# A change to a kernel

A Trainium2 kernel in raw Bass. Each change is traced through the code before it is run; then its result is given, and at the end why.

## The inputs

From the reference program:

~~~python
D_MODEL = 1024
BATCH = 1
SEQ = 512
DEPTH = 2
DEC_BATCH = 1
DEC_SEQ = 32
PAST_LEN = 128
CHUNK = 64
N_MIXERS = 2
N_POOL_LAYERS = (DEPTH + 1) // 2
N_ATTN_LAYERS = DEPTH // 2
POOL_WINDOWS = (2, 4, 8, 16)
N_POOL_GROUPS = 4
POOL_GROUP = D_MODEL // N_POOL_GROUPS
POOL_HIST = max(POOL_WINDOWS) - 1
N_HEADS = 16
HEAD_DIM = D_MODEL // N_HEADS
LEFT_CHUNKS = 8
BAND_CHUNKS = LEFT_CHUNKS + 1
REL_MAX = 256
N_REL = CHUNK + REL_MAX
N_GROUPS = 4
EXPERTS_PER_GROUP = 8
N_EXPERTS = N_GROUPS * EXPERTS_PER_GROUP
TOP_K = 2
D_EXPERT = D_MODEL // 2
MOE_BLOCK = 128
EPS = 1e-6
kernel_name = "streaming_pool_bandattn_hmoe"
f32 = jnp.float32
_drawn_inputs = setup_inputs
def setup_inputs(seed: int = 0) -> dict:
    key = jax.random.key(seed)
    ks = jax.random.split(key, 24)
    def nrm(k, shape, scale):
        return scale * jax.random.normal(k, shape, f32)
    kv_keep = min(LEFT_CHUNKS * CHUNK, PAST_LEN)
    return {
        "x_prompt": nrm(ks[0], (BATCH, SEQ, D_MODEL), 1.0),
        "x_sample": nrm(ks[1], (DEC_BATCH, DEC_SEQ, D_MODEL), 1.0),
        "cache_pool": nrm(ks[2], (N_POOL_LAYERS, DEC_BATCH, POOL_HIST, D_MODEL), 1.0),
        "cache_k": nrm(ks[3], (N_ATTN_LAYERS, DEC_BATCH, kv_keep, N_HEADS, HEAD_DIM), 1.0),
        "cache_v": nrm(ks[4], (N_ATTN_LAYERS, DEC_BATCH, kv_keep, N_HEADS, HEAD_DIM), 1.0),
        "norm_mix": 1.0 + nrm(ks[5], (DEPTH, D_MODEL), 0.02),
        "norm_ffn": 1.0 + nrm(ks[6], (DEPTH, D_MODEL), 0.02),
        "pool_w": nrm(ks[7], (N_POOL_LAYERS, N_POOL_GROUPS, POOL_GROUP, POOL_GROUP), POOL_GROUP ** -0.5),
        "pool_scale": 0.3 + nrm(ks[8], (N_POOL_LAYERS, D_MODEL), 0.05),
        "attn_w_qkv": nrm(ks[9], (N_ATTN_LAYERS, D_MODEL, 3 * D_MODEL), D_MODEL ** -0.5),
        "attn_w_o": nrm(ks[10], (N_ATTN_LAYERS, D_MODEL, D_MODEL), D_MODEL ** -0.5),
        "attn_q_gain": 1.0 + nrm(ks[11], (N_ATTN_LAYERS, HEAD_DIM), 0.02),
        "attn_k_gain": 1.0 + nrm(ks[12], (N_ATTN_LAYERS, HEAD_DIM), 0.02),
        "attn_rel_bias": nrm(ks[13], (N_ATTN_LAYERS, N_HEADS, N_REL), 0.1),
        "moe_w_r1": nrm(ks[14], (DEPTH, D_MODEL, N_GROUPS), D_MODEL ** -0.5),
        "moe_b_r1": nrm(ks[15], (DEPTH, N_GROUPS), 0.01),
        "moe_w_r2": nrm(ks[16], (DEPTH, N_GROUPS, D_MODEL, EXPERTS_PER_GROUP), D_MODEL ** -0.5),
        "moe_b_r2": nrm(ks[17], (DEPTH, N_GROUPS, EXPERTS_PER_GROUP), 0.01),
        "moe_w_gate": nrm(ks[18], (DEPTH, N_EXPERTS, D_MODEL, D_EXPERT), D_MODEL ** -0.5),
        "moe_w_up": nrm(ks[19], (DEPTH, N_EXPERTS, D_MODEL, D_EXPERT), D_MODEL ** -0.5),
        "moe_w_down": nrm(ks[20], (DEPTH, N_EXPERTS, D_EXPERT, D_MODEL), D_EXPERT ** -0.5),
    }
def setup_inputs(seed=0):
    import zlib
    import numpy as np
    out = dict(_drawn_inputs(seed))
    spreads = {}
    factors = {'attn_q_gain': 6.623, 'attn_k_gain': 3.13, 'moe_b_r1': 3.589, 'attn_rel_bias': 2.718}
    for name, (base, spread) in spreads.items():
        noise = np.random.default_rng([zlib.crc32(name.encode()), seed]).standard_normal(out[name].shape)
        drawn = base * np.exp(spread * noise) if base else spread * noise
        out[name] = __import__('jax').numpy.asarray(drawn.astype(out[name].dtype))
    for name, factor in factors.items():
        out[name] = (out[name] * factor).astype(out[name].dtype)
    return out
~~~

## The kernel

This version passes the check below. Parts that the changes do not touch are left out, as marked.

~~~python
from contextlib import ExitStack
import numpy as np
import concourse.bass as bass
from concourse import mybir
P = 128
F32 = mybir.dt.float32
F32R = mybir.dt.float32r
I32 = mybir.dt.int32
ALU = mybir.AluOpType
ACT = mybir.ActivationFunctionType
AX = mybir.AxisListType
EPS = 1e-6
POOL_WINDOWS = (2, 4, 8, 16)
HIST = max(POOL_WINDOWS) - 1
HALO = 16
BLK = 64
NEG = -1e30
PAD = 4096.0
CHUNK = 64
REL_MAX = 256
def shape_constants(T, NT, NB, NEXP, EPG, NG):
    cols, parts = {}, []
    SS = T - (NT - 1) * P
    def put(name, a):
        a = np.asarray(a, np.float32)
        if a.ndim == 1:
            a = np.broadcast_to(a, (P, a.size))
        a = a.reshape(P, -1)
        at = sum(x.shape[1] for x in parts)
        cols[name] = (at, a.shape[1])
        parts.append(a)
    p = np.arange(P)
    put("ident", np.eye(P))
    put("flip", np.eye(P)[::-1])
    put("before", p[:, None] < p[None, :])
    put("ones", np.ones((P, P)))
    put("fold", p[:, None] % SS == np.arange(SS)[None, :])
    d = p[None, :] - p[:, None]
    bands = []
    for g, w in enumerate(POOL_WINDOWS):
        inside = (d >= 0) & (d < w)
        bands += [inside / np.float32(w) - np.eye(P),
# ... lines 43 to 55 left out
    slot = np.arange(BLK)
# ... lines 57 to 64 left out
def encoder(nc, A, O, cols):
    S, D = A["x_prompt"].shape[1:]
    SS = A["x_sample"].shape[1]
    T = S + SS
    NT = -(-T // P)
    ROWS = [P] * (NT - 1) + [SS]
    assert S == (NT - 1) * P and SS == 32 and T == S + SS
    KT = D // P
    NH, HD = A["cache_k"].shape[3:]
    PAIRS = NH // 2
    KEEP = A["cache_k"].shape[2]
    L, NEXP, _, FE = A["moe_w_gate"].shape
    FT = FE // P
    NG = A["moe_w_r1"].shape[2]
    EPG = A["moe_w_r2"].shape[3]
    NR = NG + NEXP
    OVF = (2 * T - 1) // BLK
    NB = NEXP + OVF
# ... lines 83 to 85 left out
    SLOTS = 3
    QUARTERS = 4
    SLOT = KT * 512
# ... lines 89 to 94 left out
    with ctx:
        def sb(name, shape, dt=F32):
            return ctx.enter_context(nc.sbuf_tensor(name, shape, dt))
        def sem(name):
            return ctx.enter_context(nc.semaphore(name))
        def per_layer(name):
            return [sem(f"{name}_{l}") for l in range(L)]
        ring = sb("ring", [P, SLOTS, SLOT])
        pair_at = -(-nc.sbuf_base // 32) * 32
        pair = sb("pair", [P, 2, SLOT])
# ... lines 105 to 110 stand in the diff
        hT_hi = nc.alloc_sbuf_tensor_at("hT_hi", [P, KT, S], F32R, offset=third_at)
        hT_lo = nc.alloc_sbuf_tensor_at("hT_lo", [P, KT, S], F32R, offset=third_at + 4 * KT * S)
# ... lines 113 to 121 stand in the diff
        rstd = sb("rstd", [P, 4, NT])
        spare = sb("spare", [P, 2])
        idx_gather = sb("idx_gather", [BLK, NB], I32)
        idx_scatter = sb("idx_scatter", [BLK, NB], I32)
        slot_gate = sb("slot_gate", [BLK, NB])
        ovf_expert = sb("ovf_expert", [1, OVF], I32)
        ovf_count = sb("ovf_count", [1, 1], I32)
        gcol = [sb(f"gcol{u}", [BLK, 1], I32) for u in range(2)]
        scol = [sb(f"scol{u}", [BLK, 1], I32) for u in range(2)]
        ps = ctx.enter_context(nc.psum_tensor("ps", [P, 8, 512], F32))
        def const(name, rows=P):
            at, n = cols[name]
            return cst[0:rows, at:at + n]
        ident = const("ident")
# ... lines 136 to 144 left out
        at = NT * D
        BUFFERS = 3
        gate_slots = [ring[:, 0, :], pair[:, 0, :], third_pair[:, 0, 0:SLOT]]
        up_slots = [ring[:, 1, :], pair[:, 1, :], third_pair[:, 1, 0:SLOT]]
# ... lines 149 to 159 left out
            "p (c n) -> p c n", c=2 * len(POOL_WINDOWS))
        y_tmp = qk_flat[:, 3 * D + 2 * PW * len(POOL_WINDOWS):4 * D + 2 * PW * len(POOL_WINDOWS)]
# ... lines 162 to 167 stand in the diff
            flat = nat[:, :] if where == "nat" else qk_flat
            a = flat[:, taken[where]:taken[where] + n]
            taken[where] += n
            assert taken[where] <= (NT * D if where == "nat" else 2 * KT * T), where
            names = "abcd"[:len(shape)]
# ... lines 173 to 178 stand in the diff
            r[name] = scratch("nat", NT)
        for name in ("gate", "exp", "step", "slot", "blk", "away"):
# ... lines 181 to 197 stand in the diff
        LOGIT_COLS = 104
        rw_all = sb("rw", [P, KT * NR + LOGIT_COLS - NR])
# ... lines 200 to 222 left out
        HEADS_A_GROUP = P // SS
# ... lines 224 to 235 left out
        consts_in = sem("consts_in")
# ... lines 237 to 243 left out
        gate_in = [sem(f"gate_in{s}") for s in range(BUFFERS)]
        up_in = [sem(f"up_in{s}") for s in range(BUFFERS)]
# ... lines 246 to 257 left out
        rows_out = sem("rows_out")
# ... lines 259 to 265 left out
        route_exp_in = sem("route_exp_in")
        route_exp = sem("route_exp")
# ... lines 268 to 274 stand in the diff
        scol_set = per_layer("scol_set")
        gathered = [[sem(f"gathered{l}_{u}") for u in range(2)] for l in range(L)]
# ... lines 277 to 282 left out
        gu_ps = sem("gu_ps")
# ... lines 284 to 311 left out
        k_out = [sem(f"k_out{i}") for i in range(NT)]
        v_out = sem("v_out")
# ... lines 314 to 321 left out
        s_ps = sem("s_ps")
# ... lines 323 to 334 left out
        wg = A["moe_w_gate"].rearrange("l e (p k) f -> (l e) p (k f)", k=KT)
        wu = A["moe_w_up"].rearrange("l e (p k) f -> (l e) p (k f)", k=KT)
# ... lines 337 to 349 left out
        def f32(a):
            return a.bitcast(F32)
# ... lines 352 to 359 left out
        XT_BANK, GU_BANK, HT_BANK, Y_BANK = 0, 1, 2, 3
        S_BANK, PT_BANK, OT_BANK, WO_BANK = 0, 4, 6, 7
# ... lines 362 to 368 stand in the diff
        OT_GROUP = 4
# ... lines 370 to 382 left out
        LAG = 3
        def products_at(t):
            slot = t - PAIRS - LAG
# ... lines 386 to 394 left out
        def stat(t, k, n=1):
            at = 8 * (t % 4) + k
# ... lines 397 to 408 left out
        def _(sp):
# ... lines 410 to 416 left out
            sp.dma_start(band_w, A["pool_w"][0].rearrange("g (k p) n -> p (g k) n", p=P)).then_inc(pool_maps_in, 16)
            load_x(2)
            sp.dma_start(pool_scale, A["pool_scale"][0:1, :].broadcast_to((P, D))).then_inc(pool_scale_in, 16)
            load_x(3)
            load_x(4)
            sp.dma_start(pool_h[SS:SS + HIST, NT - 1, :], A["cache_pool"][0, 0]).then_inc(hist_in, 16)
            def weights(w, e):
                return w[bass.ds(e, 1)].rearrange("e p n -> (e p) n")
            def load_gate(l, b, s):
                sp.dma_start(gate_slots[s], weights(wg, b + l * NEXP)).then_inc(gate_in[s], 16)
            def load_up(l, b, s):
                sp.dma_start(up_slots[s], weights(wu, b + l * NEXP)).then_inc(up_in[s], 16)
            def load_down(l, b, s):
                sp.dma_start(down_slots[s], weights(wd, b + l * NEXP)).then_inc(down_in[s], 16)
            def load_rows(l):
                sp.wait_ge(rows_scattered, l + 1)
                for i in range(NT):
# ... lines 434 to 436 left out
                    sp.dma_start(yc[i % len(yc)][0:n, :], yb_dram[l][2 * i * P:2 * (i * P + n), :].rearrange(
# ... lines 438 to 443 stand in the diff
                load_down(l, 0, 0)
                if l == 0:
                    load_gate(l, 1, 1)
                    load_up(l, 1, 1)
                    sp.wait_ge(hT_ps, NT)
# ... lines 449 to 455 stand in the diff
                    sp.wait_ge(xn_stored[l], 16 * NT)
# ... lines 457 to 468 stand in the diff
                    load_up(l, b, s % BUFFERS)
                    sp.wait_ge(y_ps, turn * BUFFERS + (l * NEXP + s - 3))
                    load_down(l, b - 1, (s - 1) % BUFFERS)
# ... lines 472 to 478 left out
                with sp.If(n_ovf > 0):
                    sp.wait_ge(y_ps, l * NEXP + NEXP)
                    with sp.Fori(0, n_ovf) as j:
                        e = sp.value_load(ovf_expert[0:1, bass.ds(j, 1)], min_val=0, max_val=NEXP - 1)
                        sp.dma_start(gate_slots[0], weights(wg, e + l * NEXP)).then_inc(o_piece_in[l], 16)
                        sp.dma_start(up_slots[0], weights(wu, e + l * NEXP)).then_inc(o_piece_in[l], 16)
                        sp.dma_start(down_slots[0], weights(wd, e + l * NEXP)).then_inc(o_piece_in[l], 16)
                        sp.wait_ge(o_pe[l], j * 4 + 4)
                        sp.sem_inc(wait_carrier, 1)
                if l == 0:
                    for j in range(QKV_PIECES):
                        if j < 2:
                            sp.wait_ge(gu_ps, NEXP - 1)
# ... lines 492 to 497 left out
                        to = ring[:, j % SLOTS, :].rearrange("p (k e) -> p k e", k=KT)
                        sp.dma_start(to, wqkv[:, :, j * 512:(j + 1) * 512]).then_inc(piece_in[j % SLOTS], 16)
                    sp.wait_ge(quarters_used, QUARTERS * QKV_PIECES)
                    for k in range(KT):
                        sp.wait_ge(s_ps, k + 2)
# ... lines 503 to 508 stand in the diff
                pool.dma_start(rw_groups, A["moe_w_r1"][l].rearrange("(p k) g -> p (k g)", k=KT)).then_inc(router_in[l], 16)
                for g in range(NG):
                    pool.dma_start(rw_experts[:, g, :],
                                   A["moe_w_r2"][l, g].rearrange("(p k) e -> p (k e)", k=KT)).then_inc(router_in[l], 16)
                pool.dma_start(r["bias"][:, 0:NG], A["moe_b_r1"][l:l + 1, :].broadcast_to((P, NG))).then_inc(router_in[l], 16)
                pool.dma_start(r["bias"][:, NG:NR], A["moe_b_r2"][l:l + 1].rearrange("o g e -> o (g e)").broadcast_to((P, NEXP))).then_inc(router_in[l], 16)
            def gather(l, j, v, half, stage):
                if stage >= 2:
                    pool.wait_ge(gathered[l][v], half * 16)
                if stage == 2:
                    pool.wait_ge(table_sb, l + 1)
                if stage >= 2:
                    pool.tensor_copy(gcol[v][:, :], idx_gather[:, bass.ds(j, 1)]).then_inc(gcol_set[l], 1)
                    pool.wait_ge(xT_ps[l], j - 1)
                pool.wait_ge(gcol_set[l], j + 1)
                pool.sem_inc(wait_carrier, 1)
                pool.indirect_dma_start(
                    out=xg[v], out_offset=None, in_=xn_dram[l],
                    in_offset=bass.IndirectOffsetOnAxis(ap=gcol[v][:, :], axis=0),
                    bounds_check=XROWS - 1, oob_is_err=False).then_inc(gathered[l][v], 16)
# ... lines 529 to 540 left out
            def experts(l):
# ... lines 542 to 559 left out
                with pool.If(n_ovf > 0):
# ... lines 561 to 564 left out
                    with pool.Fori(0, n_ovf) as j:
                        pool.tensor_copy(gcol[0][:, :], idx_gather[:, bass.ds(j + NEXP, 1)]).then_inc(o_col[l], 1)
                        pool.tensor_copy(scol[0][:, :], idx_scatter[:, bass.ds(j + NEXP, 1)]).then_inc(o_col[l], 1)
# ... lines 568 to 584 left out
            def pack_router(l):
                pool.wait_ge(router_in[l], 16 * (NG + 3))
                pool.tensor_copy(rw[:, :, 0:NG], rw_groups.rearrange("p (k g) -> p k g", k=KT))
# ... lines 588 to 593 stand in the diff
            pack_router(0)
            experts(0)
# ... lines 596 to 598 left out
            for m in range(units):
                j, i = divmod(m, NT)
                n = ROWS[i]
                if m == 0:
                    pool.wait_ge(qk_gain_in, 32)
                    pool.tensor_scalar(qk_gain[:, 0, :], qk_gain[:, 0, :], float(HD) ** -0.5, None,
                                       ALU.mult).then_inc(gain_scaled, 1)
# ... lines 606 to 609 left out
                pool.tensor_tensor(v, v, g, ALU.mult).then_inc(q_gained, 1)
# ... lines 611 to 640 left out
            pool.dma_start(v_cache, A["cache_v"][0, 0].rearrange("t h d -> t (h d)")).then_inc(v_cache_in, 16)
# ... lines 642 to 646 left out
            for u in range(BIASES, PAIRS * TILES):
                load_bias(u)
# ... lines 649 to 658 stand in the diff
            def link(ins):
                own[0] += 1
                ins.then_inc(act_own, 1)
                act.wait_ge(act_own, own[0])
            def root_mean_square(ph, i, out):
                n = ROWS[i]
                link(act.activation(out, x[0:n, i, :], ACT.Square, accum_out=ssq[0:n, ph, i:i + 1]))
                act.activation(std[0:n, ph, i:i + 1], ssq[0:n, ph, i:i + 1], ACT.Sqrt,
                               bias=const("eps", n), scale=1.0 / D).then_inc(std_ready, 1)
            def split_att(j, quarters=range(QUARTERS)):
                for q in quarters:
                    act.wait_ge(piece_in[j % SLOTS], 16 * (j // SLOTS + 1))
                    if j == 0:
                        act.wait_ge(gu_ps, NEXP)
# ... lines 673 to 749 left out
            def hidT_out(l, b):
                act.wait_ge(hidT_ps[l], b + 1)
                act.activation(hidT[:, :], ps[:, HT_BANK, 0:FT * BLK], ACT.Copy).then_inc(hidT_sb[l], 1)
# ... lines 753 to 757 left out
            def experts(l):
                xT_out(l, 0, 0)
                def body(b, par, half, stage):
# ... lines 761 to 764 left out
                    act.wait_ge(gu_ps, b + (l * NEXP + 1))
# ... lines 766 to 768 left out
                    if stage < NEXP - 1:
                        xT_out(l, b + 1, 1 - par)
                blocks(act, body)
# ... lines 772 to 777 stand in the diff
                        act.wait_ge(o_pe[l], j * 4 + 1)
                        act.activation(xT[:, 0, :], ps[:, XT_BANK, :], ACT.Copy).then_inc(o_act[l], 1)
# ... lines 780 to 782 left out
                        act.activation(hidT[:, :], ps[:, HT_BANK, 0:FT * BLK], ACT.Copy).then_inc(o_act[l], 1)
# ... lines 784 to 788 left out
            for k in range(2):
                src = A["attn_q_gain" if k == 0 else "attn_k_gain"]
                act.dma_start(qk_gain[:, k, :], src[0:1, :].broadcast_to((P, HD))).then_inc(qk_gain_in, 16)
# ... lines 792 to 864 left out
            def weights(t):
                n = unit_keys(t)
                for hd in range(unit_heads(t)):
                    act.wait_ge(s_biased, heads_through(t - 1) + hd + 1)
                    p = p_sb[t % 4][hd][:, 0:n]
                    act.activation(p, p, ACT.Exp, scale=-1.0, bias=stat(t, hd),
                                   accum_out=stat(t, 2 + hd)).then_inc(p_ready, 1)
            def pT_out(t):
# ... lines 873 to 875 left out
                to = pT_sb[t % 2][0]
# ... lines 877 to 934 left out
        def _(dve):
            own = [0]
            def link(ins):
                own[0] += 1
                ins.then_inc(dve_own, 1)
                dve.wait_ge(dve_own, own[0])
# ... lines 941 to 996 left out
            def bc(a, shape, axis):
                return a.unsqueeze(axis).broadcast_to(shape)
            def route(l):
# ... lines 1000 to 1047 left out
                for k in range(2):
                    a4 = r[f"a{k}"].unsqueeze(2).broadcast_to((P, NT, NG, EPG))
# ... lines 1050 to 1083 stand in the diff
                link(V.reduce_sum(r["step"], ts, AX.X))
                link(V.scalar_tensor_tensor(out=r["blk"], in0=off, scalar=float(NEXP - 1), in1=r["step"],
                                            op0=ALU.add, op1=ALU.add))
                V.scalar_tensor_tensor(out=r["slot"], in0=r["step"], scalar=-float(BLK), in1=pos,
                                       op0=ALU.mult, op1=ALU.add)
                link(V.tensor_tensor(r["away"], r["exp"], r["blk"], ALU.subtract))
# ... lines 1090 to 1126 stand in the diff
                    dve.wait_ge(scattered[l][v], half * 16)
                V.tensor_copy(yb[v][:, 0:512], ps[0:BLK, Y_BANK, :]).then_inc(y_lo[l], 1)
            def gated(j):
                return V.scalar_tensor_tensor(out=hidden, in0=silu, scalar=slot_gate[:, bass.ds(j, 1)],
                                              in1=ps[0:BLK, GU_BANK, :], op0=ALU.mult, op1=ALU.mult)
            def experts(l):
                def body(b, par, half, stage):
# ... lines 1134 to 1140 stand in the diff
                y_out(l, NEXP - 2, 0, NEXP // 2 - 1, NEXP - 2)
                y_out(l, NEXP - 1, 1, NEXP // 2 - 1, NEXP - 1)
                n_ovf = dve.value_load(ovf_count[0:1, 0:1], min_val=0, max_val=OVF)
# ... lines 1144 to 1149 left out
            def combine(l, i):
                n = ROWS[i]
                rows = yc[i % len(yc)]
                dve.wait_ge(yc_in[i], 16 * (l + 1))
                link(V.tensor_tensor(rows[0:n, 0:D], rows[0:n, 0:D], rows[0:n, D:2 * D], ALU.add))
                V.tensor_tensor(x[0:n, i, :], x[0:n, i, :], rows[0:n, 0:D], ALU.add).then_inc(x_done[l], 1)
# ... lines 1156 to 1266 left out
        def _(pe):
            mm = nc.tensor.matmul
            def keep_busy(n, bank, rows, cols):
                for _ in range(n):
                    mm(ps[:, bank, :], rows, cols, start=True, stop=True, skip_group_check=True)
# ... lines 1272 to 1275 left out
            def transposes(ph, i):
                n = ROWS[i]
                at = turn(ph, i)
                pe.wait_ge(h_ready, ph * NT + at + 1)
                behind = 1 if ph == 2 else 2
                if at >= behind:
                    pe.wait_ge(hT_hi_sb, (ph - 1) * NT + at - behind + 1)
                    pe.wait_ge(hT_sb, (ph - 1) * NT + at - behind + 1)
                b = transposed_bank(ph, i)
                row = rows_h[0:n, i, :] if ph == 2 else route_row(i)
                src = row.rearrange("p (c k) -> p k c", k=KT)
                for k in range(KT):
                    last = nc.tensor.transpose(ps[:, b + k // 4, 128 * (k % 4):128 * (k % 4) + n],
                                               src[:, k, :], ident[0:n, 0:n])
                last.then_inc(hT_ps, 1)
            pe.wait_ge(spare_set, 2)
            keep_busy(6, 0, xT_flat[:, 0:P], xT_flat[:, 0:512])
            pe.wait_ge(consts_in, 16)
            some = cst[:, 0:512]
            pe.wait_ge(bands_in, 16)
            def deltas(i):
                n = ROWS[i]
                pe.wait_ge(h_ready, i + 1)
                if i >= 2:
# ... lines 1300 to 1305 left out
                for c in range(KT):
                    g = c * P // PW
                    at = slice(c * P, (c + 1) * P)
                    out = ps[:, 2 * (i % 2) + c // 4, 128 * (c % 4):128 * (c % 4) + n]
                    if i == NT - 1:
                        rows = SS + HIST
# ... lines 1312 to 1338 left out
            def route(l):
                ph = 1 + 2 * l
                def logits(i):
# ... lines 1342 to 1344 left out
                    bank, at = LOGIT_BANKS[l] + (i == NT - 1), i % (NT - 1) * LOGIT_COLS
# ... lines 1346 to 1368 left out
                    logits(NT - 1)
# ... lines 1370 to 1399 stand in the diff
                    last = mm(ps[0:BLK, GU_BANK, :], rows, up[:, at], start=(k == 0), stop=(k == KT - 1))
                return last
            def down(slot):
                for k in range(FT):
                    rows = hidT[:, k * BLK:(k + 1) * BLK]
                    at = k * D
# ... lines 1406 to 1413 left out
            def experts(l):
# ... lines 1415 to 1428 left out
                def body(b, par, half, s, turn, stage):
                    if stage:
                        transpose_hidden(b - 1, stage - 1)
# ... lines 1432 to 1450 stand in the diff
                with pe.Fori(0, turns) as it:
                    for b in range(BLOCKS_PEELED, BLOCKS_PEELED + SIX):
                        body(it * SIX + b, b % 2, it * BUFFERS + b // 2, b % BUFFERS, it * 2 + b // BUFFERS, BLOCKS_PEELED)
# ... lines 1454 to 1458 left out
                with pe.If(n_ovf > 0):
                    pe.wait_ge(y_lo[l], NEXP)
                    pe.wait_ge(y_hi[l], NEXP)
                    with pe.Fori(0, n_ovf) as j:
# ... lines 1463 to 1468 left out
                        gate_up(0, gate_slots[0], up_slots[0]).then_inc(o_pe[l], 1)
# ... lines 1470 to 1492 left out
            def token_quarter(m, i, q):
                n = ROWS[i]
                for kk in range(KT // QUARTERS):
                    k = q * KT // QUARTERS + kk
                    at = slice(kk * 512, (kk + 1) * 512)
# ... lines 1498 to 1500 left out
            def sample_quarter(m, q):
                for kk in range(KT // QUARTERS):
                    k = q * KT // QUARTERS + kk
                    at = slice(kk * 512, (kk + 1) * 512)
                    rows = hT_sample[:, k, :]
# ... lines 1506 to 1578 left out
            def scores(t):
# ... lines 1580 to 1584 left out
                if t < PROMPT_UNITS:
                    i, pr = unit(t)
                    n = unit_keys(t)
                    for first in range(0, n, 256):
                        at = slice(first, min(n, first + 256))
                        for hd in range(2):
                            rows = slice(HD * hd, HD * (hd + 1))
                            last = mm(ps[:, bank + hd, at], qT[rows, pr, tok(i)], kT[rows, pr, at], start=True, stop=True)
                else:
                    for a in range(HEADS_A_GROUP):
                        h = (t - PROMPT_UNITS) * HEADS_A_GROUP + a
                        rows = slice(HD * (h % 2), HD * (h % 2 + 1))
# ... lines 1597 to 1615 left out
            def values(t):
                pe.wait_ge(pT_first, t + 1)
                if t < PROMPT_UNITS:
# ... lines 1619 to 1622 left out
                    at = pr % OT_GROUP * P
# ... lines 1624 to 1645 left out
            def sample_product(hf):
# ... lines 1647 to 1650 left out
                for k in range(KT):
                    at = k % HEADS_A_GROUP * SS
# ... lines 1653 to 1693 left out
def kernel(**inputs):
# ... lines 1695 to 1706 left out
    B, S, D = inputs["x_prompt"].shape
    SS = inputs["x_sample"].shape[1]
    T = S + SS
    NEXP = inputs["moe_w_gate"].shape[1]
    NG, _, EPG = inputs["moe_w_r2"].shape[1:]
# ... lines 1712 to 1714 left out
    consts, bands, cols = shape_constants(T, -(-T // P), NEXP + (2 * T - 1) // BLK, NEXP, EPG, NG)
    give("consts", consts)
    give("bands", bands)
    NH, HD = inputs["cache_k"].shape[3:]
# ... lines 1719 to 1725 left out
~~~

## The check

Each version is built for the chip and then run in the instruction-level simulator with its race detector on. The run must end, and the outputs must be finite and agree with the reference within bounds. A version can fail by a data race, a semaphore race, a deadlock, NaN or inf, wrong values, a read of memory that it has not written, or a refusal by the build. The simulator fills memory that was never written with NaN and refuses most reads of bytes that still belong to an earlier tile.

## Change 1, to the kernel above

~~~diff
--- before.py
+++ after.py
@@ -105,6 +105,7 @@
         w_hi = nc.alloc_sbuf_tensor_at("w_hi", [P, QUARTERS, QUART], F32R, offset=pair_at)
         w_lo = nc.alloc_sbuf_tensor_at("w_lo", [P, QUARTERS, QUART], F32R, offset=pair_at + 4 * SLOT)
         x = sb("x", [P, NT, D])
+        nat_at = -(-nc.sbuf_base // 32) * 32
         nat = sb("nat", [P, NT * D])
         third_at = -(-nc.sbuf_base // 32) * 32
         third_pair = sb("third_pair", [P, 2, KT * T])
@@ -113,9 +114,12 @@
         hT_sample = nc.alloc_sbuf_tensor_at("hT_sample", [P, KT, 2 * SS], F32R, offset=third_at + 8 * KT * S)
         xT = sb("xT", [P, 2, KT * BLK])
         hidT = sb("hidT", [P, FT * BLK])
+        qk_at = -(-nc.sbuf_base // 32) * 32
         qk = sb("qk", [P, 2, KT * T])
         gain = sb("gain", [P, D])
+        cst_at = -(-nc.sbuf_base // 32) * 32
         cst = sb("cst", [P, A["consts"].shape[1]])
+        counting = nc.alloc_sbuf_tensor_at("counting", [P, 2, P], F32R, offset=cst_at + 4 * cols["before"][0])
         qk_gain = sb("qk_gain", [P, 2, HD])
         ssq = sb("ssq", [P, 4, NT])
         std = sb("std", [P, 4, NT])
@@ -162,6 +166,7 @@
         dT_at = 4 * D + 2 * PW * len(POOL_WINDOWS)
         dT = [qk_flat[:, dT_at + u * D:dT_at + (u + 1) * D].rearrange("p (c t) -> p c t", c=KT) for u in range(2)]
         assert dT_at + 2 * D <= 2 * KT * T
+        FIRST = 2
         taken = {"nat": 2 * D, "qk": route_at}
         def scratch(where, *shape):
             n = int(np.prod(shape))
@@ -173,6 +178,12 @@
             if len(shape) > 1:
                 a = a.rearrange(f"p ({' '.join(names)}) -> p {' '.join(names)}", **dict(zip(names, shape)))
             return a
+        def rounded(name, where, *shape):
+            at = taken[where] = -(-taken[where] // 8) * 8
+            scratch(where, *shape)
+            base = nat_at if where == "nat" else qk_at
+            t = nc.alloc_sbuf_tensor_at(name, [P, *shape], F32R, offset=base + 4 * at)
+            return t[(slice(None),) * (len(shape) + 1)]
         PT = 2 * NT
         r = {}
         for name in ("m1", "s1", "pg", "kk", "ma", "mb", "dg", "eg", "den", "rden"):
@@ -181,17 +192,18 @@
             r[name] = scratch("nat", PT)
         r["pos_off"] = scratch("nat", 2, PT)
         r["A"] = scratch("nat", 2, NT, NEXP)
-        r["Vt"] = scratch("nat", 2, NT, NB)
-        r["Vr"] = scratch("nat", 2, NT, 2, NB)
+        r["first"] = rounded("first_rows", "nat", 2 * NT, FIRST)
+        r["Vg"] = scratch("nat", 2, NT, NB)
         r["logit"] = scratch("nat", NT, NR)
         for name in ("d1", "e1", "eq1", "oh1"):
             r[name] = scratch("nat", NT, NG)
         for name in ("l2", "l2b", "eq2", "a0", "a1"):
             r[name] = scratch("nat", NT, EPG)
-        r["M"] = scratch("nat", NT, NEXP)
+        r["M"] = rounded("chosen_rows", "nat", NT, NEXP)
         for name in ("extra", "incl", "offs"):
             r[name] = scratch("nat", NEXP)
-        r["S"] = scratch("qk", PT, BLK)
+        r["S"] = rounded("slot_rows", "qk", PT, BLK)
+        r["Vi"] = rounded("index_rows", "qk", 2, NT, 2, NB)
         r["tmp"] = scratch("qk", max(2 * PT * NEXP, NEXP * STEPS, OVF * NEXP))
         r["tmp2"] = scratch("qk", max(PT * NB, OVF * NEXP))
         r["bias"] = sb("router_bias", [P, NR])[:, :]
@@ -268,7 +280,10 @@
         chosen = sem("chosen")
         ranks_ps = sem("ranks_ps")
         slots_ready = sem("slots_ready")
-        tokens_ps = sem("tokens_ps")
+        index_ps = sem("index_ps")
+        first_ps = sem("first_ps")
+        half_gu_ps = sem("half_gu_ps")
+        halves_in = sem("halves_in")
         table_ps = sem("table_ps")
         table_sb = sem("table_sb")
         gcol_set = per_layer("gcol_set")
@@ -362,7 +377,8 @@
         WO_SAMPLE_BANKS = (7, 5)
         RAW_BANKS, QKT_BANK = 6, 6
         QK_TILES = [(0, 1), (2, 3), (4,)]
-        LOGIT_BANKS, TOKENS_BANK, TABLE_BANK = (6, 4), 1, 3
+        LOGIT_BANKS, INDEX_BANK, TABLE_BANK = (6, 4), 2, 3
+        FIRST_BANK, SPARE_BANK = 5, 4
         TILES = NT - 1
         PROMPT_UNITS = PAIRS * TILES
         UNITS = PROMPT_UNITS + GROUPS
@@ -438,6 +454,8 @@
                         "(t k) d -> t (k d)", k=2)).then_inc(yc_in[i], 16)
             for l in range(L):
                 if l == 1:
+                    sp.wait_ge(s_ps, UNITS)
+                    load_down(1, 1, 1)
                     sp.wait_ge(oT_sb, OT_ALL)
                 load_gate(l, 0, 0)
                 load_up(l, 0, 0)
@@ -449,7 +467,6 @@
                     sp.wait_ge(xn_stored[l], 16 * NT)
                     load_down(l, 1, 1)
                 else:
-                    load_down(l, 1, 1)
                     sp.wait_ge(att_y, 2 * NT)
                     load_gate(l, 1, 1)
                     load_up(l, 1, 1)
@@ -457,12 +474,16 @@
                 sp.wait_ge(logit_ps, 2 * (l + 1))
                 load_gate(l, 2, 2)
                 load_up(l, 2, 2)
+                sp.wait_ge(half_gu_ps, l + 1)
+                for to, w in ((gate_slots[0], wg), (up_slots[0], wu)):
+                    sp.dma_start(to[:, 0:SLOT // 2], weights(w, 3 + l * NEXP)[:, 0:SLOT // 2]).then_inc(halves_in, 16)
+                sp.wait_ge(gu_ps, l * NEXP + 1)
+                sp.dma_start(gate_slots[0][:, SLOT // 2:SLOT],
+                             weights(wg, 3 + l * NEXP)[:, SLOT // 2:SLOT]).then_inc(gate_in[0], 16)
+                sp.dma_start(up_slots[0][:, SLOT // 2:SLOT],
+                             weights(wu, 3 + l * NEXP)[:, SLOT // 2:SLOT]).then_inc(up_in[0], 16)
                 sp.wait_ge(table_sb, l + 1)
-                sp.wait_ge(gathered[l][0], 16)
                 load_down(l, 2, 2)
-                sp.wait_ge(gu_ps, l * NEXP + 1)
-                load_gate(l, 3, 0)
-                load_up(l, 3, 0)
                 def body(b, turn, s):
                     sp.wait_ge(gu_ps, turn * BUFFERS + (l * NEXP + s - 2))
                     load_gate(l, b, s % BUFFERS)
@@ -503,6 +524,10 @@
                         sp.dma_start(wo_all[:, k, :], wo[:, k, :]).then_inc(wo_in, 16)
                 else:
                     load_rows(1)
+            sp.wait_ge(v_out, 16 * 2 * NT)
+            for i in range(NT):
+                sp.wait_ge(k_out[i], 32)
+            sp.wait_ge(rows_out, 32 + 16 * NT)
         @block.gpsimd
         def _(pool):
             def load_router(l):
@@ -588,6 +613,9 @@
                 pool.tensor_copy(rw[:, :, NG:NR].rearrange("p k (g e) -> p g k e", g=NG),
                                  rw_experts.rearrange("p g (k e) -> p g k e", k=KT)).then_inc(rw_set, 1)
             pool.memset(rw_all[:, KT * NR:], 0.0)
+            pool.wait_ge(consts_in, 16)
+            pool.tensor_copy(counting[:, 0, :], const("before"))
+            pool.tensor_copy(counting[:, 1, :], const("ones"))
             pool.wait_ge(x_in[NT - 1], 16)
             pool.wait_ge(delta_ps, 1)
             load_router(0)
@@ -649,10 +677,6 @@
                 hide_later_chunk(u - 1)
             hide_later_chunk(PAIRS * TILES - 1)
             experts(1)
-            pool.wait_ge(rows_out, 32 + 16 * NT)
-            pool.wait_ge(v_out, 16 * 2 * NT)
-            for i in range(NT):
-                pool.wait_ge(k_out[i], 32)
         @block.scalar
         def _(act):
             own = [0]
@@ -772,6 +796,7 @@
                 y_out(l, NEXP - 2, 0, NEXP // 2 - 1, NEXP - 2)
                 hidT_out(l, NEXP - 1)
                 y_out(l, NEXP - 1, 1, NEXP // 2 - 1, NEXP - 1)
+                act.wait_ge(table_sb, l + 1)
                 n_ovf = act.value_load(ovf_count[0:1, 0:1], min_val=0, max_val=OVF)
                 with act.If(n_ovf > 0):
                     with act.Fori(0, n_ovf) as j:
@@ -1050,34 +1075,37 @@
                     ins = V.tensor_tensor(r["A"][:, k, :, :].rearrange("p i (g e) -> p i g e", g=NG), a4, oh4, ALU.mult)
                 link(ins)
                 V.tensor_tensor(r["M"], r["A"][:, 0, :, :], r["A"][:, 1, :, :], ALU.add).then_inc(chosen, 1)
+                token = const("token").unsqueeze(1).broadcast_to((P, 2, NT))
+                V.tensor_tensor(r["first"].rearrange("p (k i) b -> p k i b", k=2), r["A"][:, :, :, 0:FIRST],
+                                bc(token, (P, 2, NT, FIRST), 3), ALU.mult)
                 chosen_rows = r["A"].rearrange("p k i e -> p (k i) e")
                 sp = (P, PT, NEXP)
                 tmp = r["tmp"][:, 0:2 * PT * NEXP].rearrange("p (v m e) -> p v m e", v=2, e=NEXP)
                 link(V.tensor_tensor(tmp[:, 0, :, :], chosen_rows, bc(const("iota_expert"), sp, 1), ALU.mult))
                 link(V.reduce_sum(r["exp"], tmp[:, 0, :, :], AX.X))
-                dve.wait_ge(route_exp, l * 2 + 2)
-                link(V.reduce_sum(r["s1"], r["e1"], AX.X))
-                V.tensor_scalar(r["den"], r["eg"], 1.0, None, ALU.add)
-                link(V.reciprocal(r["pg"], r["s1"]))
-                V.reciprocal(r["rden"], r["den"])
-                link(V.tensor_tensor(r["pg"], r["pg"], const("valid"), ALU.mult))
-                link(V.tensor_tensor(r["gate"][:, 0:NT], r["pg"], r["rden"], ALU.mult))
-                link(V.tensor_tensor(r["gate"][:, NT:PT], r["gate"][:, 0:NT], r["eg"], ALU.mult))
                 dve.wait_ge(ranks_ps, l + 1)
                 ranks = ps[:, 0, 0:NT * NEXP].rearrange("p (i e) -> p i e", e=NEXP)
                 cnt = ps[:, 0, NT * NEXP:(NT + 1) * NEXP]
+                pos, off = r["pos_off"][:, 0, :], r["pos_off"][:, 1, :]
+                so, sn, s4 = (P, PT, BLK), (P, PT, NB), (P, 2, NT, NB)
+                link(V.tensor_tensor(tmp[:, 0, :, :].rearrange("p (k i) e -> p k i e", k=2), r["A"],
+                                     bc(ranks, (P, 2, NT, NEXP), 1), ALU.mult))
+                link(V.reduce_sum(pos, tmp[:, 0, :, :], AX.X))
+                V.tensor_tensor(r["S"], bc(pos, so, 2), bc(const("iota_slot"), so, 1),
+                                ALU.is_equal).then_inc(slots_ready, 1)
                 sc = (P, NEXP, STEPS)
                 t = r["tmp2"][:, 0:NEXP * STEPS].rearrange("p (e s) -> p e s", e=NEXP)
                 link(V.tensor_tensor(t, bc(cnt, sc, 2), bc(const("steps"), sc, 1), ALU.is_gt))
-                V.tensor_tensor(tmp[:, 0, :, :].rearrange("p (k i) e -> p k i e", k=2), r["A"],
-                                bc(ranks, (P, 2, NT, NEXP), 1), ALU.mult)
+                dve.wait_ge(first_ps, l + 1)
+                for u in range(FIRST):
+                    V.tensor_scalar(gcol[u][:, :], ps[0:BLK, FIRST_BANK, u:u + 1], PAD, None,
+                                    ALU.add).then_inc(gcol_set[l], 1)
                 link(V.reduce_sum(r["extra"], t, AX.X))
                 link(V.tensor_tensor_scan(out=r["incl"], data0=const("ones")[:, 0:NEXP], data1=r["extra"],
                                           initial=0.0, op0=ALU.mult, op1=ALU.add))
                 link(V.tensor_tensor(r["offs"], r["incl"], r["extra"], ALU.subtract))
                 link(V.tensor_tensor(tmp[:, 1, :, :], chosen_rows, bc(r["offs"], sp, 1), ALU.mult))
-                link(V.reduce_sum(r["pos_off"], tmp, AX.X))
-                pos, off = r["pos_off"][:, 0, :], r["pos_off"][:, 1, :]
+                link(V.reduce_sum(off, tmp[:, 1, :, :], AX.X))
                 ts = r["tmp2"][:, 0:PT * STEPS].rearrange("p (m s) -> p m s", m=PT)
                 ss = (P, PT, STEPS)
                 link(V.tensor_tensor(ts, bc(pos, ss, 2), bc(const("steps"), ss, 1), ALU.is_ge))
@@ -1090,37 +1118,35 @@
                 link(V.scalar_tensor_tensor(out=r["away"], in0=r["step"], scalar=0.0, in1=r["away"],
                                             op0=ALU.is_equal, op1=ALU.mult))
                 link(V.tensor_tensor(r["blk"], r["blk"], r["away"], ALU.add))
-                so, sn, s4 = (P, PT, BLK), (P, PT, NB), (P, 2, NT, NB)
                 tb = r["tmp2"][:, 0:PT * NB].rearrange("p (m b) -> p m b", m=PT)
+                tb4 = tb.rearrange("p (k i) b -> p k i b", k=2)
+                V.tensor_tensor(r["S"], bc(r["slot"], so, 2), bc(const("iota_slot"), so, 1), ALU.is_equal)
                 link(V.tensor_tensor(tb, bc(r["blk"], sn, 2), bc(const("iota_block"), sn, 1), ALU.is_equal))
-                V.tensor_tensor(r["S"], bc(r["slot"], so, 2), bc(const("iota_slot"), so, 1), ALU.is_equal)
-                tb4 = tb.rearrange("p (k i) b -> p k i b", k=2)
-                V.tensor_tensor(r["Vt"], tb4, bc(const("token").unsqueeze(1).broadcast_to((P, 2, NT)), s4, 3),
+                V.tensor_tensor(r["Vi"][:, :, :, 0, :], tb4, bc(token, s4, 3), ALU.mult)
+                V.tensor_tensor(r["Vi"][:, :, :, 1, :], tb4,
+                                bc(const("row").rearrange("p (k i) -> p k i", k=2), s4, 3),
                                 ALU.mult).then_inc(slots_ready, 1)
-                V.tensor_tensor(r["Vr"][:, :, :, 0, :], tb4, bc(const("row").rearrange("p (k i) -> p k i", k=2), s4, 3),
-                                ALU.mult)
-                V.tensor_tensor(r["Vr"][:, :, :, 1, :], tb4, bc(r["gate"].rearrange("p (k i) -> p k i", k=2), s4, 3),
+                dve.wait_ge(route_exp, l * 2 + 2)
+                link(V.reduce_sum(r["s1"], r["e1"], AX.X))
+                V.tensor_scalar(r["den"], r["eg"], 1.0, None, ALU.add)
+                link(V.reciprocal(r["pg"], r["s1"]))
+                V.reciprocal(r["rden"], r["den"])
+                link(V.tensor_tensor(r["pg"], r["pg"], const("valid"), ALU.mult))
+                link(V.tensor_tensor(r["gate"][:, 0:NT], r["pg"], r["rden"], ALU.mult))
+                link(V.tensor_tensor(r["gate"][:, NT:PT], r["gate"][:, 0:NT], r["eg"], ALU.mult))
+                V.tensor_tensor(r["Vg"], tb4, bc(r["gate"].rearrange("p (k i) -> p k i", k=2), s4, 3),
                                 ALU.mult).then_inc(slots_ready, 1)
-                dve.wait_ge(tokens_ps, l + 1)
-                for u in range(2):
-                    V.tensor_scalar(gcol[u][:, :], ps[0:BLK, TOKENS_BANK, u:u + 1], PAD, None,
-                                    ALU.add).then_inc(gcol_set[l], 1)
-                V.tensor_scalar(idx_gather[:, :], ps[0:BLK, TOKENS_BANK, 0:NB], PAD, None, ALU.add)
-                dve.wait_ge(slots_ready, 2 * l + 2)
                 so = (P, OVF, NEXP)
                 ta = r["tmp"][:, 0:OVF * NEXP].rearrange("p (b e) -> p b e", e=NEXP)
-                tb = r["tmp2"][:, 0:OVF * NEXP].rearrange("p (b e) -> p b e", e=NEXP)
-                iota_o = bc(const("iota_block")[:, 0:OVF], so, 2)
-                V.tensor_tensor(ta, iota_o, bc(r["offs"], so, 1), ALU.is_ge)
-                link(V.tensor_tensor(tb, iota_o, bc(r["incl"], so, 1), ALU.is_lt))
-                link(V.tensor_tensor(ta, ta, tb, ALU.mult))
-                link(V.tensor_tensor(ta, ta, bc(const("iota_expert"), so, 1), ALU.mult))
+                link(V.tensor_tensor(ta, bc(const("iota_block")[:, 0:OVF], so, 2), bc(r["incl"], so, 1), ALU.is_ge))
                 link(V.reduce_sum(r["extra"][:, 0:OVF], ta, AX.X))
-                link(V.tensor_copy(ovf_expert[0:1, :], r["extra"][0:1, 0:OVF]))
+                V.tensor_copy(ovf_expert[0:1, :], r["extra"][0:1, 0:OVF])
                 V.tensor_copy(ovf_count[0:1, :], r["incl"][0:1, NEXP - 1:NEXP])
+                dve.wait_ge(index_ps, l + 1)
+                V.tensor_scalar(idx_gather[:, :], ps[0:BLK, INDEX_BANK, 0:NB], PAD, None, ALU.add)
+                V.tensor_scalar(idx_scatter[:, :], ps[0:BLK, INDEX_BANK, NB:2 * NB], PAD, None, ALU.add)
                 dve.wait_ge(table_ps, l + 1)
-                V.tensor_scalar(idx_scatter[:, :], ps[0:BLK, TABLE_BANK, 0:NB], PAD, None, ALU.add)
-                V.tensor_copy(slot_gate[:, :], ps[0:BLK, TABLE_BANK, NB:2 * NB]).then_inc(table_sb, 1)
+                V.tensor_copy(slot_gate[:, :], ps[0:BLK, TABLE_BANK, 0:NB]).then_inc(table_sb, 1)
             def y_out(l, j, v, half, stage):
                 dve.wait_ge(y_ps, j + (l * NEXP + 1))
                 if stage >= 2:
@@ -1134,7 +1160,9 @@
                     if stage >= 2:
                         y_out(l, b - 2, par, half - 1, stage - 2)
                     dve.wait_ge(silu_sb[l], b + 1)
-                    if stage:
+                    if stage == 0:
+                        dve.wait_ge(table_sb, l + 1)
+                    else:
                         dve.wait_ge(hidT_ps[l], b)
                     gated(b).then_inc(hidden_sb[l], 1)
                 blocks(dve, body)
@@ -1370,30 +1398,34 @@
                 keep_busy(6, 0, ident, some)
                 pe.wait_ge(chosen, l + 1)
                 M = r["M"]
-                mm(ps[:, 0, 0:NT * NEXP], const("before"), M.rearrange("p i e -> p (i e)"), start=True, stop=True,
+                mm(ps[:, 0, 0:NT * NEXP], counting[:, 0, :], M.rearrange("p i e -> p (i e)"), start=True, stop=True,
                    skip_group_check=True)
                 for i in range(NT):
                     behind = ps[:, 0, (i + 1) * NEXP:(NT + 1) * NEXP].rearrange("p (k e) -> p k e", e=NEXP)
-                    last = mm(behind, const("ones"), M[:, i, :].unsqueeze(1).broadcast_to((P, NT - i, NEXP)),
+                    last = mm(behind, counting[:, 1, :], M[:, i, :].unsqueeze(1).broadcast_to((P, NT - i, NEXP)),
                               start=False, stop=True, skip_group_check=True)
                 last.then_inc(ranks_ps, 1)
-                def table(out, rows):
-                    for m in range(PT):
-                        last = mm(out, r["S"][:, m, :], rows[:, m, :], start=(m == 0), stop=(m == PT - 1))
-                    return last
-                keep_busy(7, 2, ident, some)
-                pe.wait_ge(slots_ready, 2 * l + 1)
-                table(ps[0:BLK, TOKENS_BANK, 0:NB], r["Vt"].rearrange("p k i b -> p (k i) b")).then_inc(tokens_ps, 1)
-                pe.wait_ge(slots_ready, 2 * l + 2)
-                table(ps[0:BLK, TABLE_BANK, 0:2 * NB],
-                      r["Vr"].rearrange("p k i c b -> p (k i) (c b)")).then_inc(table_ps, 1)
+                keep_busy(3, SPARE_BANK, ident, some)
+                pe.wait_ge(slots_ready, 3 * l + 1)
+                table(ps[0:BLK, FIRST_BANK, 0:FIRST], r["S"], r["first"]).then_inc(first_ps, 1)
+            def table(out, slots, rows):
+                for m in range(PT):
+                    last = mm(out, slots[:, m, :], rows[:, m, :], start=(m == 0), stop=(m == PT - 1))
+                return last
+            def tables(l):
+                pe.wait_ge(slots_ready, 3 * l + 2)
+                table(ps[0:BLK, INDEX_BANK, 0:2 * NB], r["S"],
+                      r["Vi"].rearrange("p k i c b -> p (k i) (c b)")).then_inc(index_ps, 1)
+                pe.wait_ge(slots_ready, 3 * l + 3)
+                table(ps[0:BLK, TABLE_BANK, 0:NB], f32(r["S"]),
+                      r["Vg"].rearrange("p k i b -> p (k i) b")).then_inc(table_ps, 1)
             def block_transposes(u):
                 src = xg[u].rearrange("s (c k) -> s k c", k=KT)
                 for k in range(KT):
                     last = nc.tensor.transpose(ps[:, XT_BANK, k * BLK:(k + 1) * BLK], src[:, k, :], ident[0:BLK, 0:BLK])
                 return last
-            def gate_up(buf, gate, up):
-                for k in range(KT):
+            def gate_up(buf, gate, up, ks=range(KT)):
+                for k in ks:
                     at = slice(k * 512, (k + 1) * 512)
                     rows = xT[:, buf, k * BLK:(k + 1) * BLK]
                     mm(ps[BLK:P, GU_BANK, :], rows, gate[:, at], start=(k == 0), stop=(k == KT - 1))
@@ -1432,19 +1464,27 @@
                     pe.wait_ge(xT_sb[l], b + 1)
                     pe.wait_ge(gate_in[s], landed(l, s, turn))
                     pe.wait_ge(up_in[s], landed(l, s, turn))
+                    if stage == BUFFERS:
+                        pe.wait_ge(halves_in, 32 * (l + 1))
                     pe.sem_inc(wait_carrier, 1)
-                    gate_up(par, gate_slots[s], up_slots[s]).then_inc(gu_ps, 1)
+                    if stage == 0:
+                        gate_up(par, gate_slots[s], up_slots[s], range(KT // 2)).then_inc(half_gu_ps, 1)
+                        gate_up(par, gate_slots[s], up_slots[s], range(KT // 2, KT)).then_inc(gu_ps, 1)
+                        tables(l)
+                    else:
+                        gate_up(par, gate_slots[s], up_slots[s]).then_inc(gu_ps, 1)
                     if stage < NEXP - 1:
                         pe.wait_ge(gathered[l][1 - par], (half + par) * 16 + 16)
                         pe.sem_inc(wait_carrier, 1)
                         block_transposes(1 - par).then_inc(xT_ps[l], 1)
                     if stage:
                         down_block(b - 1, (s - 1) % BUFFERS, turn - (s == 0), stage - 1)
-                keep_busy(3, HT_BANK, ident, some)
+                keep_busy(8, SPARE_BANK, ident, some)
                 pe.wait_ge(gathered[l][0], 16)
                 block_transposes(0).then_inc(xT_ps[l], 1)
-                pe.wait_ge(table_sb, l + 1)
                 for b in range(BLOCKS_PEELED):
+                    if b == 1:
+                        pe.wait_ge(table_sb, l + 1)
                     body(b, b % 2, b // 2, b % BUFFERS, b // BUFFERS, b)
                 SIX = 2 * BUFFERS
                 turns = (NEXP - 1 - BLOCKS_PEELED) // SIX
~~~

### Trace

**Step 1. The hunks.**
- Allocation: `nat_at`, `qk_at`, `cst_at`; `counting` F32R [128,2,128] placed over the `before` and `ones` columns of `cst`.
- - Scratch: `rounded` places F32R views; `first` [10,2], `M`, `S` and `Vi` [2,5,2,48] are F32R; `Vi` and `Vg` replace `Vt` and `Vr`.
- Semaphores: `index_ps`, `first_ps`, `half_gu_ps`, `halves_in`. Banks: INDEX 2, FIRST 5, SPARE 4, TABLE 3.
- sync: `load_down(1,1,1)` moves earlier; block 3's gate and up load in halves; `gathered[l][0]` wait removed; final waits arrive from gpsimd.
- gpsimd: two copies into `counting`; final waits leave.
- scalar: a `table_sb` wait before `value_load`.
- vector: `route` reordered, three `slots_ready` increments a layer, new overflow-expert formula, `table_sb` wait at stage 0.
- tensor: F32R ranks, a `first` table, `tables(l)` inside block 0, `gate_up` in two halves, `table_sb` wait moved to block 1.

**Step 2. Placement.** T=544, NT=5, PT=10, NEXP=32, OVF=1087//64=16, NB=48. In `cols`, `ident` is 0–127, `flip` 128–255, `before` 256–383, `ones` 384–511. So `counting` starts 1024 bytes into `cst` and covers exactly `before` then `ones`. `rounded` aligns to 8 elements and calls `scratch`, which advances `taken` and asserts the limit; the view offset is `base + 4 * at` with the same `at`. The new views therefore cannot share columns with other scratch of the same list.

**Step 3. Who writes `counting` before it is read?** Pool writes it after `consts_in`, with no increment. Later Pool copies in `pack_router` carry `rw_set`. The Trainium skill's GPSIMD page says that each core starts an instruction after its own share of the previous one, and completion needs all eight cores, so a later Pool completion covers the earlier copies. The router weights come from those `rw_set` copies; the exact PE wait is in left-out lines. The ranks matmul then follows `chosen`, downstream of the logits. The vector scan reads `ones` after `ranks_ps`; 1.0 is unchanged by rounding.

**Step 4. Could another reader collide with that copy?** `some = cst[:, 0:512]` includes columns 256–511. `keep_busy(6, 0, ident, some)` in `route` comes after the logits. Any `keep_busy` with `some` between `consts_in` and PE's wait for `rw_set` would be unordered with the Pool copy. The printed warm-up before `consts_in` uses `xT_flat`; lines 1312–1338 are left out. No printed line shows a collision; this stays a residual risk.

**Step 5. First table values.** `S = (pos == slot)` with `pos` the rank within the chosen expert. Multiplied by `A[...,0:2] * token`, summed over 10 tiles, column u names the token at rank 0–63 of expert u. Blocks 0 and 1 are those experts' first blocks, where `slot = pos - 64*step` has step 0, so the result agrees with the full table. An empty slot yields 0 + 4096, beyond the rows, as before.

Is F32R exact here? If `token` and `row` are offset by −4096, as the added PAD suggests, magnitudes are about 3009–4096 and need 12 significant bits. S is 0 or 1 and one term is nonzero per slot. The skill does not state F32R's width; the gate table avoids the matter with `f32(r["S"])` and float32 `Vg`.

**Step 6. Vector order.** `pos` is linked before the first S. S increments `slots_ready` to 3l+1; `dve.wait_ge(first_ps, l + 1)` precedes the second S, closing the overwrite against PE's reading. Each S, `Vi`, `Vg` arrival gives 3l+1, 3l+2, 3l+3, as PE expects (1,2,3 then 4,5,6). `tb` in `tmp2` survives until `Vg`, since the gate chain writes only small tiles. The delayed `route_exp` wait still precedes `e1` and `eg`.

The overflow formula counts experts with `incl <= o`. With totals 0,0,2,2,… block 0 gives 2, the first expert whose cumulative count exceeds 0. For unused o it gives 32, but the loop stops at `n_ovf`, so that entry is not loaded.

**Step 7. PSUM.** Ranks are in bank 0. Both vector reads of bank 0 finish through links before `gcol` is written; `block_transposes(0)` to bank 0 needs the gather that uses `gcol`. That closes bank 0. In layer 1 logits occupy banks 4 and 5; `keep_busy` and the first table follow `chosen`, which depends on the logits having been read. Index is in HT bank 2, gates in Y bank 3: `tables(l)` runs in block 0, and `if b == 1: pe.wait_ge(table_sb, l + 1)` comes before `transpose_hidden(0)` and `down_block(0)`. Vector reads both banks before raising `table_sb`. GU is bank 1 and untouched by tables.

**Step 8. Could this wait in a circle?** Vector raises `slots_ready` 3l+2 and 3l+3 without needing block 0's SiLU; PE issues tables after block 0's `gate_up`, which needs gather 0, `xT_sb` and slot 0. Gather 0 needs only `gcol_set` 1, gather 1 needs 2; both come before the vector's `index_ps` wait. After `table_ps`, vector raises `table_sb`, then runs `gated(0)`. PE's block 1 waits on that. No cycle appears.

**Step 9. Half loads.** SLOT is 4096, `SLOT//2` is 2048, and k=0..3 at 512 columns covers exactly 2048. `half_gu_ps` rides on the last matmul of k=3; matmuls complete in program order per the skill's TensorE page, so both operands' halves are free. Second halves follow `gu_ps` ≥ 32l+1. They add 16 to `gate_in[0]` and `up_in[0]`, matching one former load. Stage 3 also waits `halves_in` ≥ 32, then 64: two DMAs of 16 per layer, so only full arrival meets it. If `BLOCKS_PEELED` is 3 the loop repeats a satisfied wait.

**Step 10. Removed waits.** `gathered[l][0]` before `load_down(l,2,2)` is implied: PE waited for it before the `gu_ps` increment that sync now awaits. The Pool tail waits reappear at sync's end with equal counts. The pool `gather` already waits `table_sb` at stage 2. Scalar's overflow load gains its own wait, and `gated(0)` waits before reading `slot_gate`.

**Step 11. `load_down(1,1,1)` after `s_ps >= UNITS`, ahead of `oT_sb`.** Which bytes does `down_slots[1]` own? Lines 149–159 are left out. The chosen wait fits memory last read by the scores (qT, kT), and PE increments it per unit. If the slot instead held probabilities or values, a race would follow; nothing printed says so.

**Step 12. Weighing.** Banks, counts, scratch reuse and the half loads close on printed lines. The riskiest new access is the block-3 half load into slot 0, closed by `sp.wait_ge(half_gu_ps, l + 1)`. Remaining doubt lies in unseen uses of `some` and the place of `down_slots[1]`. The forecast is that the version passes.

Verdict before the run: it passes the check (chance of passing: 71 in 100).

### Result

The version read memory that it had not written, or went out of bounds.

~~~text
RuntimeError: Attempt to read data for sbuf tensor cst (id: 20) accessed memory that's potentially conflicting with
  - counting_54 (line 122, 
~~~

## Trying a fix

The refused read goes through `cst`; the conflicting tensor is `counting`, allocated at line 122. The message is cut before it names the reader. `counting` covers columns 256 to 511 of `cst`. Once Pool writes it, these bytes belong to `counting`, but the change leaves readers through `cst`: `some = cst[:, 0:512]` in `keep_busy(6, 0, ident, some)` and later warm-up calls, and `const("ones")[:, 0:NEXP]` in the scan. Equal values do not restore ownership, so Step 3's rounding argument misses this. The added line that allocates over `cst_at` set it off. A repair can give the rounded copy other bytes. Scratch in `nat` suits: replacing `Vt` and `Vr` by `Vg` and `first` freed about 940 elements, and `counting` takes 256. As `nat` is reused, Vector must refill it per layer.

~~~diff
--- before.py
+++ after.py
@@ -118,7 +118,5 @@
         qk = sb("qk", [P, 2, KT * T])
         gain = sb("gain", [P, D])
-        cst_at = -(-nc.sbuf_base // 32) * 32
         cst = sb("cst", [P, A["consts"].shape[1]])
-        counting = nc.alloc_sbuf_tensor_at("counting", [P, 2, P], F32R, offset=cst_at + 4 * cols["before"][0])
         qk_gain = sb("qk_gain", [P, 2, HD])
         ssq = sb("ssq", [P, 4, NT])
@@ -201,4 +199,5 @@
             r[name] = scratch("nat", NT, EPG)
         r["M"] = rounded("chosen_rows", "nat", NT, NEXP)
+        counting = rounded("counting", "nat", 2, P)
         for name in ("extra", "incl", "offs"):
             r[name] = scratch("nat", NEXP)
@@ -614,7 +613,4 @@
                                  rw_experts.rearrange("p g (k e) -> p g k e", k=KT)).then_inc(rw_set, 1)
             pool.memset(rw_all[:, KT * NR:], 0.0)
-            pool.wait_ge(consts_in, 16)
-            pool.tensor_copy(counting[:, 0, :], const("before"))
-            pool.tensor_copy(counting[:, 1, :], const("ones"))
             pool.wait_ge(x_in[NT - 1], 16)
             pool.wait_ge(delta_ps, 1)
@@ -1075,4 +1071,6 @@
                     ins = V.tensor_tensor(r["A"][:, k, :, :].rearrange("p i (g e) -> p i g e", g=NG), a4, oh4, ALU.mult)
                 link(ins)
+                V.tensor_copy(counting[:, 0, :], const("before"))
+                V.tensor_copy(counting[:, 1, :], const("ones"))
                 V.tensor_tensor(r["M"], r["A"][:, 0, :, :], r["A"][:, 1, :, :], ALU.add).then_inc(chosen, 1)
                 token = const("token").unsqueeze(1).broadcast_to((P, 2, NT))
~~~

No write lands on `cst` after its load, so its readers keep their bytes. Vector fills `counting` ahead of `M`, and the `chosen` increment on `M` orders both copies before the ranks matmuls, as with other unlinked Vector writes. The `nat` total stays below that of the version before the change. New risk lies in left-out uses of `nat` near these columns, and in a second fault hidden so far, such as the early `load_down(1, 1, 1)`. Passing is more likely than not. Chance of passing: 70 in 100.

The patched version passed the check.

The pass confirms that a `counting` apart from `cst` removes the refused read; which reader tripped is unproven, and a chip run of the patched version is not run. The patch cures the overlap without a new wait. It gives up Pool's single fill: Vector now copies twice a layer, ahead of `chosen`. "As `nat` is reused" between the layers rests on left-out lines, and no run tested a single fill there.

## Why change 1 failed

The rule that fits the message and the passing run is that written bytes answer to the name that last wrote them, whatever values they hold. Before the change the constants had one name, so no later write could take them from their readers.

By the code only the checker objects: the copies put back the same zeros and ones. A chip run of the failing version is not run.

The trace in hindsight. Step 4 met the place and left it as a residual risk. It saw that `some = cst[:, 0:512]` covers columns 256 to 511, placed `keep_busy(6, 0, ident, some)` after the logits, and ended "No printed line shows a collision; this stays a residual risk". It asked only whether read and copy were ordered. With the copies likely ahead of the logits through `rw_set`, that order leads to the refusal and does not avert it.

Step 3 erred in the same way with the scan: "1.0 is unchanged by rounding" settles the value, not which name holds the bytes. Step 2 had already computed the overlap. Carrying its range to every later use of `cst` would have shown both reads. Step 12 then named the half load as riskiest and left its doubt about `some` to unseen uses, though a printed use already read those columns and the check announces that it refuses a read of bytes that still belong to an earlier tile.

To carry over. When a change lays a second named tensor over part of an existing one and writes through it, list every later read through the old name, wide dummy slices included, and check that none touches those bytes before the old name has written them again, even where order and values are right.
